# A change to a kernel

A Trainium2 kernel in raw Bass. Each change is traced through the code before it is run; then its result is given, and at the end why.

## The inputs

From the reference program:

~~~python
D_MODEL = 1024
BATCH = 1
SEQ = 256
DEPTH = 2
GRID_W = 64
CTX_LEN = 256
N_MIXERS = 3
Q_BLOCK = 128
ROPE_THETA = 10000.0
NORM_EPS = 1e-6
N_MOD = 6
MLA_HEADS = 8
MLA_Q_LORA = 512
MLA_KV_LORA = 256
MLA_NOPE = 128
MLA_ROPE = 64
MLA_V = 128
CONV_WIDTH = 3
CONV_DIM = D_MODEL
GQA_HEADS = 16
GQA_KV_HEADS = 8
GQA_HEAD_DIM = 128
MOE_GROUPS = 4
MOE_EXPERTS_PER_GROUP = 8
MOE_EXPERTS = MOE_GROUPS * MOE_EXPERTS_PER_GROUP
MOE_TOP_K = 2
MOE_FF = 512
MOE_BLOCK = 128
N_A_LAYERS = DEPTH // 2
N_B_LAYERS = DEPTH - N_A_LAYERS
RMS_EPS = 1e-6
GATED_NORM_EPS = 1e-5
SSM_EXPAND = 2
SSM_D_INNER = SSM_EXPAND * D_MODEL
SSM_HEAD_DIM = 64
SSM_N_HEADS = SSM_D_INNER // SSM_HEAD_DIM
SSM_N_GROUPS = 8
SSM_D_STATE = 128
SSM_CONV = 4
SSM_CHUNK = 128
SSM_CONV_DIM = SSM_D_INNER + 2 * SSM_N_GROUPS * SSM_D_STATE
SSM_IN_DIM = SSM_D_INNER + SSM_CONV_DIM + SSM_N_HEADS
ATT_PATTERNS = ((128, 1), (512, 4), (2048, 16))
ATT_N_GROUPS = len(ATT_PATTERNS)
ATT_HEAD_DIM = 128
def setup_inputs(seed=0):
    out = dict(first_inputs(seed))
    for name, value in second_inputs(seed + 1).items():
        if name != "x":
            out[name + "_2"] = value
    return out
def setup_inputs(seed=0):
    import zlib
    import numpy as np
    out = dict(_drawn_inputs(seed))
    spreads = {}
    factors = {'mla_g_q': 8.0,
     'mla_g_kv': 5.9,
     'a_norm_2': 3.796,
     'ssm_conv_b_2': 4.102,
     'ssm_d_2': 53.328,
     'ssm_norm_2': 5.718,
     'kv_norm_2': 8.0,
     'b_norm_2': 8.0,
     'ffn_norm_2': 5.367}
    for name, (base, spread) in spreads.items():
        noise = np.random.default_rng([zlib.crc32(name.encode()), seed]).standard_normal(out[name].shape)
        drawn = base * np.exp(spread * noise) if base else spread * noise
        out[name] = __import__('jax').numpy.asarray(drawn.astype(out[name].dtype))
    for name, factor in factors.items():
        out[name] = (out[name] * factor).astype(out[name].dtype)
    return out
~~~

## The kernel

This version passes the check below. Parts that the changes do not touch are left out, as marked.

~~~python
# ... lines 1 to 3 stand in the diff
from concourse import mybir
from concourse.alu_op_type import AluOpType as ALU
F32 = mybir.dt.float32
F32R = mybir.dt.float32r
I32 = mybir.dt.int32
U32 = mybir.dt.uint32
ACT = mybir.ActivationFunctionType
AX = mybir.AxisListType
P = 128
# ... lines 13 to 18 stand in the diff
CTX = 256
N_MOD = 6
# ... lines 21 to 23 left out
MLA_ROPE = 64
# ... lines 25 to 29 left out
GROUPS = 4
PER_GROUP = 8
EXPERTS = GROUPS * PER_GROUP
FF = 512
KF = FF // P
# ... lines 35 to 49 left out
ROPE_DIM = ATT_D // 4
# ... lines 51 to 57 left out
def column_layout():
    parts = [("cond", (KD, 2)), ("b_mod", (2, N_MOD * KD)), ("norm_mix", (2, KD)), ("norm_ffn", (2, KD)),
# ... lines 60 to 63 left out
    at, out = 0, {}
    for name, shape in parts:
# ... lines 66 to 68 left out
def row_layout():
    parts = [("route_bias_0", GROUPS + EXPERTS), ("route_bias_1", GROUPS + EXPERTS), ("first_4", GROUPS),
             ("first_8", PER_GROUP), ("count", P), ("dt_bias", HEADS), ("a_log", HEADS), ("d_skip", HEADS)]
    at, out = 0, {}
# ... lines 73 to 79 left out
class Signal:
    def __init__(self, sem, step=1):
        self.sem, self.step, self.n, self.values, self.known = sem, step, 0, {}, False
    def up(self, *key):
        self.n += self.step
        if key:
            self.mark(*key)
        return self.sem, self.step
    def mark(self, *key):
        assert self.known or key not in self.values, key
        assert not self.known or self.values[key] == self.n, key
        self.values[key] = self.n
    def at(self, *key):
        return self.sem, self.values[key] if self.known else 1
    def now(self):
        return self.sem, self.n
    def restart(self):
        self.n, self.known = 0, True
class Gate:
    def __init__(self, engine):
        self.engine, self.passed = engine, {}
    def wait_ge(self, sem, value):
        if value > self.passed.get(sem, 0):
            self.passed[sem] = value
            self.engine.wait_ge(sem, value)
# ... lines 105 to 113 left out
class Arena:
    def __init__(self, tensor, size, rounded):
        self.tensor, self.size, self.at, self.rounded = tensor, size, 0, rounded
    def take_twins(self, *shape):
        at = self.at
        plain = self.take(*shape)
        self.at = at
        return plain, self.take(*shape, tensor=self.rounded)
    def take_rounded(self, *shape):
        return self.take(*shape, tensor=self.rounded)
    def take(self, *shape, tensor=None):
        n = int(np.prod(shape))
        view = shaped((tensor or self.tensor)[:, self.at:self.at + n], shape)
        self.at += n
        assert self.at <= self.size, (self.at, self.size)
        return view
def shaped(view, shape):
    if len(shape) > 1:
        names = " ".join("abc"[:len(shape)])
        view = view.rearrange(f"p ({names}) -> p {names}", **dict(zip("abc", shape[:-1])))
    return view
def along(ap, n):
    return ap.unsqueeze(len(ap.shape)).broadcast_to([*ap.shape, n])
def across(ap, n, dim=1):
    shape = list(ap.shape)
    return ap.unsqueeze(dim).broadcast_to([*shape[:dim], n, *shape[dim:]])
class Banks:
    def __init__(self, psum, first):
        self.psum, self.first, self.table = psum, first, {}
        self.restart()
    def restart(self):
        self.turn, self.held, self.emptied = 0, set(), [self.first] * len(self.psum)
    def next(self, signal, *key):
        while self.turn in self.held:
            self.turn = (self.turn + 1) % len(self.psum)
        b, self.turn = self.turn, (self.turn + 1) % len(self.psum)
        (before, name), self.emptied[b], self.table[key] = self.emptied[b], (signal, key), b
        return self.psum[b], before.at(*name)
# ... lines 152 to 154 left out
        self.held.discard(self.table[key])
    def of(self, *key):
# ... lines 157 to 169 stand in the diff
        self.size = max(first + int(np.prod(shape)) for shape, first, *_ in pieces)
# ... lines 171 to 179 stand in the diff
        ring.landed[slot].mark(self.name)
    def landed(self):
        return self.ring.landed[self.number % RING].at(self.name)
    def cut(self, tensors, n=0):
        return [shaped(tensors[(self.number + n) % RING][:, first:first + int(np.prod(shape))], shape)
                for shape, first, *_ in self.pieces]
    def raw(self):
        return self.cut(self.ring.slots)
    def high(self):
        return self.cut(self.ring.rounded, 1)
    def low(self):
        return self.cut(self.ring.rounded)
# ... lines 192 to 198 stand in the diff
        ring, slot, n = self.ring, self.number % RING, self.size
        w.wait_ge(*self.k.act.at("high", self.name))
        e.tensor_tensor(ring.rounded[slot][:, 0:n].bitcast(F32R), ring.slots[slot][:, 0:n],
                        ring.rounded[(self.number + 1) % RING][:, 0:n], ALU.subtract
# ... lines 203 to 208 stand in the diff
        source = k.a["w_mod"][layer].rearrange("(k p) n -> p k n", p=P)
        self.chunks = {at: Chunk(k, ("w_mod", layer, at), ((KD, 512), 0, source[:, :, at * 512:(at + 1) * 512]), split=False)
                       for at in range(first, self.end)}
    def fetch(self, e, w, at):
        self.chunks[at].fetch(e, w)
    def open_tensor(self, e, w):
        k, key = self.k, ("mod", self.layer, self.first)
        _, emptied = k.banks.next(k.dve, *key)
        k.banks.hold(*key)
        w.wait_ge(*emptied)
    def step_tensor(self, e, w, at, turn=True):
        k, chunk = self.k, self.chunks[at]
        bank, emptied = k.banks.next(k.act, "mod row", self.layer, at)
        w.wait_ge(*emptied)
        w.wait_ge(*chunk.landed())
        (weights,) = chunk.raw()
        end = k.product(e, bank[0:2, :], lambda i: k.silu_cond[:, i, :], lambda i: weights[:, i, :], KD)
# ... lines 226 to 229 left out
    def turn_tensor(self, e, w, at):
        k, bank = self.k, self.k.banks.of("mod", self.layer, self.first)
# ... lines 232 to 235 left out
        end.then_inc(*k.pe.up("mod turn", self.layer, at))
# ... lines 237 to 239 left out
    def step_scalar(self, e, w, at):
        k = self.k
        w.wait_ge(*k.pe.at("mod row", self.layer, at))
        if at - 2 >= self.first:
            w.wait_ge(*k.pe.at("mod turn", self.layer, at - 2))
        bank = k.banks.of("mod row", self.layer, at)
        e.activation(self.row(at)[0:2, :], bank[0:2, :], ACT.Copy).then_inc(*k.act.up("mod row", self.layer, at))
    def close_vector(self, e, w):
        k, dve = self.k, self.k.dve
        tiles = slice(4 * self.first, 4 * self.end)
        bank = k.banks.of("mod", self.layer, self.first)
        out = bank[:, 2 * tiles.start:2 * tiles.stop].rearrange("p (m c) -> p m c", c=2)
        mod = k.mod[:, self.layer, :, :]
        w.wait_ge(*k.pe.at("mod turn", self.layer, self.end - 1))
        e.tensor_tensor(mod[:, tiles, :], out, along(k.col("b_mod")[:, self.layer, tiles], 2), ALU.add
                        ).then_inc(*dve.up("mod", self.layer, self.first))
        for which, (j, norm) in enumerate(((1, "norm_mix"), (4, "norm_ffn"))):
# ... lines 257 to 261 left out
class Squares:
    def __init__(self, k, name, T, buffers, per=1):
        self.k, self.name, self.T, self.buffers, self.per = k, name, T, buffers, per
# ... lines 265 to 270 left out
    def open_tensor(self, e, w):
        k = self.k
        _, emptied = k.banks.next(k.dve, "mean", self.name)
# ... lines 274 to 294 left out
class Kernel:
    def __init__(self, nc, ctx, a):
        self.nc, self.ctx, self.a = nc, ctx, a
        self.signals = []
        self.pe, self.act, self.dve, self.pool = (
            self.counted(n) for n in ("matmul_done", "scalar_done", "vector_done", "gpsimd_done"))
        self.constants = self.counted("constants_landed", 16)
        self.psum = [ctx.enter_context(nc.psum_tensor(f"bank_{i}", [P, BANK], F32)) for i in range(8)]
        self.banks = Banks(self.psum, (self.constants, ("constants",)))
        self.ring = Ring(self)
        self.layout, ncol = column_layout()
        self.row_at, nrow = row_layout()
        self.cols, self.rows = self.sb("cols", [P, ncol]), self.sb("rows", [P, nrow])
        self.mats = self.sb("mats", [P, len(MATS), P])
        self.X = self.sb("residual", [P, KD, SEQ + CTX])
        self.A, self.A_rounded = self.twins("normed", [P, KD, SEQ + CTX])
        self.rstd = self.sb("rstd", [P, SEQ + CTX])
        self.mod = self.sb("mod", [P, 2, N_MOD * KD, 2])
        self.gain = self.sb("gain", [P, 2, 2, KD, 2])
        self.silu_cond = self.sb("silu_cond", [P, KD, 2])
        self.arena_size = 17600
        self.arena_tensor, self.arena_rounded = self.twins("arena", [P, self.arena_size])
    def counted(self, name, step=1):
        self.signals.append(Signal(self.ctx.enter_context(self.nc.semaphore(name)), step))
        return self.signals[-1]
    def sb(self, name, shape, dt=F32):
        return self.ctx.enter_context(self.nc.sbuf_tensor(name, shape, dt))
    def twins(self, name, shape):
        at = -(-self.nc.sbuf_base // 32) * 32
# ... lines 324 to 328 left out
        at, shape = self.layout[name]
        return shaped(self.cols[:, at:at + int(np.prod(shape))], shape)
    def row(self, name):
        at, n = self.row_at[name]
# ... lines 333 to 349 left out
    def turn(self, e, out, in_, rows=P):
        return e.transpose(out, in_, self.mats[0:rows, 0, 0:rows])
    def product3(self, e, w, out, weights, values, n_k, ready, tiles=None, weights_move=False, start=True, stop=True):
# ... lines 353 to 363 left out
    def linear3_tensor(self, e, w, chunk, tag, first, n, values, n_k, T, empties, tiles=None, after=None):
        pe, (high,), (low,) = self.pe, chunk.high(), chunk.low()
# ... lines 366 to 378 left out
        bank, emptied = self.banks.next(self.dve, "mean", name)
# ... lines 380 to 402 left out
            e.tensor_tensor(low(k).bitcast(F32R), value(k), high(k), ALU.subtract).then_inc(*self.dve.up(tag, "low", k))
# ... lines 404 to 415 left out
        halves = [(c, slice(c * SEQ, (c + 1) * SEQ)) for c in range(T // SEQ)]
# ... lines 417 to 451 left out
    def __init__(self, k):
        self.k = k
# ... lines 454 to 471 left out
def k_flat(view):
    return view.rearrange("p a b -> p (a b)")
# ... lines 474 to 477 left out
        ar = k.arena()
        self.CQ = ar.take(4, T)
        ar.at = 0
        self.S = [ar.take(BANK) for _ in range(4)]
# ... lines 482 to 489 left out
        self.raw = self.KN[:, 0, :]
# ... lines 491 to 495 left out
        self.first = Modulation(k, 0, 0, 4, lambda at: early[at % 2])
# ... lines 497 to 519 left out
        self.turned = k.rstd[:, 0:SEQ]
    def probs(self, h):
        banks, T = self.k.banks, self.T
# ... lines 523 to 526 left out
        for at in range(3):
# ... lines 528 to 533 left out
        for chunk in self.w_uq:
# ... lines 535 to 537 left out
        for at in range(7, 12):
            self.rest.fetch(e, w, at)
        for chunk in self.w_o:
# ... lines 541 to 543 left out
        pe, act, dve, banks = k.pe, k.act, k.dve, k.banks
        self.first.open_tensor(e, w)
        k.mean_tensor(e, w, "mla in", k.A, KD, T, D)
        for at in range(4):
# ... lines 548 to 551 left out
        high, low = self.w_dkv.high(), self.w_dkv.low()
# ... lines 553 to 573 left out
        for c, chunk in enumerate(self.w_uq):
# ... lines 575 to 652 left out
        parts = (lambda i: self.O_high[:, i, :]), (lambda i: self.O_low[:, i, :])
# ... lines 654 to 657 left out
        for n, chunk in enumerate(self.w_o):
# ... lines 659 to 663 left out
        pe, act, dve, banks = k.pe, k.act, k.dve, k.banks
        for at, n, view in ((0, SEQ, self.cos), (SEQ, SEQ, self.sin), (2 * SEQ, P, self.rot)):
# ... lines 666 to 670 left out
        for at in range(3):
# ... lines 672 to 739 left out
        pe, act, dve, pool, banks = k.pe, k.act, k.dve, k.pool, k.banks
# ... lines 741 to 754 left out
        for buf, n_k, name, gain in ((self.CQ, 4, "cq", "g_q"), (self.CKV, 2, "ckv", "g_kv")):
# ... lines 756 to 771 left out
            e.tensor_tensor(src[:, 0:SEQ], src[:, 0:SEQ], self.turned[:, :], ALU.add).then_inc(*dve.up("turned", name))
        rotate("k", self.raw, act.at("ckv", 2))
        half = MLA_ROPE
# ... lines 775 to 825 left out
class Moe:
    def __init__(self, k, layer, T, cap, before):
        self.k, self.layer, self.T, self.cap, self.before, a = k, layer, T, cap, before, k.a
# ... lines 829 to 831 left out
        self.y_rows = k.nc.dram_tensor(f"y_rows_{layer}", [n_blocks * EXPERTS * cap, D], F32, kind="Internal").ap()
        self.router = k.counted(f"router_landed_{layer}", 16)
        self.rows_out = [k.counted(f"rows_stored_{layer}_{j}", 16) for j in range(2)]
        self.y_out = [k.counted(f"y_stored_{layer}_{j}", 16) for j in range(2)]
# ... lines 836 to 840 left out
        ar = k.arena()
# ... lines 842 to 858 left out
        self.ep, self.e_bias, self.e_sc, self.eq8 = (ar.take(NT, PER_GROUP) for _ in range(4))
        self.hot = [ar.take(NT, PER_GROUP) for _ in range(2)]
        self.both = ar.take(NT, EXPERTS)
        self.ranks, self.loads, self.most = ar.take(NT, EXPERTS), ar.take(EXPERTS), ar.take(1)
# ... lines 863 to 895 stand in the diff
        pe, act, dve, pool, banks = k.pe, k.act, k.dve, k.pool, k.banks
# ... lines 897 to 905 left out
        bank, emptied = banks.next(dve, key, "logits")
# ... lines 907 to 914 left out
        for t in range(NT):
            for half in range(2):
# ... lines 917 to 920 left out
                end.then_inc(*pe.up(key, "row", t, half))
        fill(2, 5)
        bank, emptied = banks.next(dve, key, "ranks")
# ... lines 924 to 935 left out
        bank, emptied = banks.next(dve, key, "index")
        w.wait_ge(*emptied)
        w.wait_ge(*dve.at(key, "slots"))
        self.index_tensor(e, bank).then_inc(*pe.up(key, "index"))
# ... lines 940 to 982 stand in the diff
        def sum_after(t):
            if t >= 0:
                self.squares.tokens_tensor(e, w, t, slice(t * P, (t + 1) * P), t == SEQ // P - 1)
        for t in range(NT):
            for half in range(2):
# ... lines 988 to 992 left out
                end.then_inc(*pe.up(key, "out", t, half))
# ... lines 994 to 1007 left out
    def turned_tensor(self, e, bank, j, lo, hi):
        cap = self.cap
        for i in range(lo, hi):
            end = self.k.turn(e, bank[:, (i - lo) * cap:(i - lo + 1) * cap],
                              self.xe[0:cap, j, :].rearrange("c (p k) -> c k p", k=KD)[:, i, :], cap)
        return end
    def gate_tensor(self, e, bank, weights, j):
        cap = self.cap
        for n in range(KF):
            end = self.k.product(e, bank[:, n * cap:(n + 1) * cap],
                                 lambda i: weights[:, i, :].rearrange("p (f n) -> p n f", n=KF)[:, n, :],
                                 lambda i: self.xt[:, j, i * cap:(i + 1) * cap], KD)
        return end
    def down_tensor(self, e, bank, n, h, v, start=True, stop=False):
        for i in range(KF):
            end = e.matmul(bank[0:self.cap, :], self.h_tile(h, i).bitcast(F32R),
                           v[:, i, n * 512:(n + 1) * 512].bitcast(F32R), start=start and i == 0, stop=stop and i == KF - 1)
        return end
    def scalar(self, e, w):
        k, layer, T, NT, cap, key = self.k, self.layer, self.T, self.NT, self.cap, self.key
        pe, act, dve, pool, banks = k.pe, k.act, k.dve, k.pool, k.banks
# ... lines 1029 to 1047 left out
        for t in range(NT):
            if t >= 2:
                w.wait_ge(*self.rows_out[t % 2].at(t - 2))
            for half in range(2):
                w.wait_ge(*pe.at(key, "row", t, half))
                e.activation(self.rows[:, t % 2, half * 512:(half + 1) * 512], banks.of(key, "row", t, half)[:, :], ACT.Copy
                             ).then_inc(*act.up(key, "row", t, half))
# ... lines 1055 to 1057 left out
            w.wait_ge(*dve.at(key, "shifted", name))
            e.activation(x, x, ACT.Exp).then_inc(*act.up(key, "exp", name))
# ... lines 1060 to 1087 stand in the diff
        for t in range(SEQ // P):
# ... lines 1089 to 1098 stand in the diff
        k.meet(w, self.before)
        for i in range(KD):
            for c in range(T // SEQ):
                cols = slice(c * SEQ, (c + 1) * SEQ)
# ... lines 1103 to 1163 left out
        bank = banks.of(key, "ranks")
# ... lines 1165 to 1196 left out
        dve.mark(key, "slots")
        w.wait_ge(*pool.at(key, "index zero"))
        w.wait_ge(*pe.at(key, "index"))
# ... lines 1200 to 1229 stand in the diff
        for t, pair in enumerate(self.ga):
            w.wait_ge(*self.back[t].at("both"))
# ... lines 1232 to 1235 left out
            for half in range(2):
                bank, c = banks.of(key, "out", t, half), t * P // SEQ
                w.wait_ge(*pe.at(key, "out", t, half))
# ... lines 1239 to 1243 left out
                dve.mark(key, "out", t, half)
        k.mean_vector(e, w, ("moe", layer), SEQ, NORM_EPS)
        k.root_vector(e, w, ("moe", layer), SEQ)
        dve.mark("end", key)
    def slot_vector(self, e, j, t, n):
# ... lines 1249 to 1257 stand in the diff
    def gpsimd(self, e, w):
        k, layer, T, NT, cap, key = self.k, self.layer, self.T, self.NT, self.cap, self.key
        pe, act, dve, pool, banks = k.pe, k.act, k.dve, k.pool, k.banks
        k.meet(w, self.before)
        e.memset(self.index, 0).then_inc(*pool.up(key, "index zero"))
        w.wait_ge(*dve.at(key, "index"))
        for t in (NT - 2, NT - 1):
# ... lines 1265 to 1277 stand in the diff
            offset = bass.IndirectOffsetOnAxis(ap=self.dest[j][:, t:t + 1].bitcast(U32), axis=0)
            return e.indirect_dma_start(out=self.ga[t][j], out_offset=None, in_=source, in_offset=offset)
        for t in range(NT):
            for j in range(2):
                step = self.back[t].up()
                with e.If(over > 0):
                    fetch_rows(self.y_rows, t, j).then_inc(*step)
                with e.Else():
                    fetch_rows(self.y_rows[0:EXPERTS * cap, :], t, j).then_inc(*step)
            self.back[t].mark("both")
# ... lines 1288 to 1294 stand in the diff
        e.wait_ge(*self.y_out[1].at(last))
        e.wait_ge(*self.gathered[0].at(last - 1))
        e.wait_ge(*self.gathered[1].at(last))
# ... lines 1298 to 1303 left out
    def more_count(self, name, it, off):
        n, turns = self.n_blocks - 1, len(self.turns)
# ... lines 1306 to 1308 left out
    def more_end(self, e, it):
        turns = len(self.turns)
        e.wait_ge(*self.more_count("matmul", it, turns + 4))
        e.wait_ge(*self.more_count("scalar", it, 4))
        e.wait_ge(*self.more_count("vector", it, turns + 4))
# ... lines 1314 to 1318 left out
    def more_views(self):
        ring = self.k.ring
        shape = lambda v, n_k: v[:, :].rearrange("p (k n) -> p k n", k=n_k)
        views = [shape(ring.slots[0], KD), shape(ring.slots[1], KD), shape(ring.slots[2], KF)]
        return views, shape(ring.rounded[2], KF)
    def more_sync(self, e, w):
# ... lines 1325 to 1327 left out
        views, _ = self.more_views()
        with e.If(self.more_flag(e) > 0):
            self.more_begin(e)
            self.more_ready(e)
            with e.Fori(0, self.n_blocks - 1, 1) as n:
                with e.Fori(0, EXPERTS, 1) as x:
                    e.wait_ge(*self.more_count("matmul", n * EXPERTS + x, 0))
                    for view, source in zip(views, (self.gate, self.up, self.down)):
                        e.dma_start(view, source[bass.ds(x, 1)].rearrange("x p k n -> p (x k) n")
                                    ).then_inc(self.more["landed"].sem, 16)
            e.wait_ge(*self.more_count("matmul", (self.n_blocks - 1) * EXPERTS, 0))
    def more_tensor(self, e):
        if isinstance(e, Count):
            return
        more, psum, turns = self.more, self.k.psum, len(self.turns)
        views, low = self.more_views()
# ... lines 1344 to 1367 left out
    def more_scalar(self, e):
        if isinstance(e, Count):
            return
        more, psum, cap, turns = self.more, self.k.psum, self.cap, len(self.turns)
        views, _ = self.more_views()
# ... lines 1373 to 1396 left out
        more, psum, cap, turns = self.more, self.k.psum, self.cap, len(self.turns)
        views, low = self.more_views()
# ... lines 1399 to 1433 left out
        more, cap = self.more, self.cap
# ... lines 1435 to 1449 left out
    def __init__(self, k, before):
        self.k, self.before, a = k, before, k.a
        ar = k.arena()
        self.C, self.V = ar.take(KD, SEQ), ar.take(2, SEQ + 2)
        (self.Z, self.Z_low), self.Z_high = ar.take_twins(KD, SEQ), ar.take_rounded(KD, SEQ)
        order = [part * D + half for half in (0, 512) for part in (1, 2, 0)]
        self.w_in = [k.weights(("conv in", n), a["conv_w_in"][0], KD, n, 512) for n in order]
        self.w_out = [k.weights(("conv out", n), a["conv_w_out"][0], KD, n * 512, 512) for n in range(2)]
        self.x_parts = k.parts_of_A()
        self.squares = Squares(k, "conv out", SEQ, [k.rstd[:, 0:SEQ], k.rstd[:, SEQ:]])
        self.tiles = [((first // P) // KD, (first // P) % KD) for first in order]
# ... lines 1461 to 1465 left out
        for chunk in self.w_in + self.w_out:
# ... lines 1467 to 1469 left out
        act, dve, banks = k.act, k.dve, k.banks
        k.meet(w, self.before)
        for chunk, (part, first) in zip(self.w_in, self.tiles):
# ... lines 1473 to 1475 left out
        parts = (lambda i: self.Z_high[:, i, :]), (lambda i: self.Z_low[:, i, :])
# ... lines 1477 to 1480 left out
        for n, chunk in enumerate(self.w_out):
# ... lines 1482 to 1486 left out
        pe, act, dve, banks, taps = k.pe, k.act, k.dve, k.banks, k.col("conv_w")
# ... lines 1488 to 1493 left out
        for n, (part, first) in enumerate(self.tiles):
# ... lines 1495 to 1514 left out
        pe, act, dve, pool, banks, taps = k.pe, k.act, k.dve, k.pool, k.banks, k.col("conv_w")
# ... lines 1516 to 1523 left out
        for n, (part, first) in enumerate(self.tiles):
# ... lines 1525 to 1557 left out
    def __init__(self, k, before):
        self.k, self.before = k, before
        ar = k.arena()
        self.squares = Squares(k, "between", SEQ, [ar.take(SEQ), ar.take(SEQ)])
# ... lines 1562 to 1590 left out
        self.k, self.before, a = k, before, k.a
        self.NC = NC = SEQ // CHUNK
        self.mask_landed = k.counted("ssm_mask_landed", 16)
        ar = k.arena()
# ... lines 1595 to 1625 left out
        for chunk in self.w_z + self.w_xbc + [self.w_dt] + self.w_out:
# ... lines 1627 to 1629 left out
        pe, act, dve, pool, banks = k.pe, k.act, k.dve, k.pool, k.banks
        k.meet(w, self.before)
        for n, chunk in enumerate(self.w_z):
# ... lines 1633 to 1960 left out
    def __init__(self, k, layer, before):
        self.k, self.layer, self.before, self.key, a = k, layer, before, ("ffn", layer), k.a
        ar = k.arena()
        self.pad = FFN_CONV - 1
        (self.H, self.H_low), self.H_high = ar.take_twins(KFF, SEQ), ar.take_rounded(KFF, SEQ)
        self.PB, self.acc = ar.take(4, 2, SEQ + self.pad), ar.take(4, 2, SEQ)
        w_up = a["ffn_w_up_2"][layer].rearrange("(k p) (j n) -> p k j n", p=P, j=2)
        self.w_up = [Chunk(k, ("ffn up", layer, n), ((KD, 256), 0, w_up[:, :, 0, n * 256:(n + 1) * 256]),
                           ((KD, 256), KD * 256, w_up[:, :, 1, n * 256:(n + 1) * 256])) for n in range(KFF // 2)]
        w_down = a["ffn_w_down_2"][layer].rearrange("(k p) n -> p k n", p=P)
        self.down = [(0, KFF % 4)] + [(f, 4) for f in range(KFF % 4, KFF, 4)]
        self.w_down = [Chunk(k, ("ffn down", layer, n), ((n_k, D), 0, w_down[:, first:first + n_k, :]))
                       for n, (first, n_k) in enumerate(self.down)]
        self.x_parts = k.parts_of_A()
        self.squares = Squares(k, ("ffn out", layer), SEQ, [k.rstd[:, 0:SEQ], k.rstd[:, SEQ:]])
# ... lines 1976 to 2372 left out
class Finish:
    def __init__(self, k, before):
        self.k, self.before = k, before
        self.stored = k.counted("result_stored", 16)
# ... lines 2377 to 2380 left out
    def scalar(self, e, w):
        k = self.k
        w.wait_ge(*k.dve.at("final 2"))
        e.dma_start(k.a["y"].rearrange("(k p) t -> p k t", p=P), k.A[:, :, 0:SEQ]).then_inc(*self.stored.up("result"))
        w.wait_ge(*self.stored.at("result"))
    def vector(self, e, w):
# ... lines 2387 to 2393 left out
        w.wait_ge(*self.stored.at("result"))
    def gpsimd(self, e, w):
        w.wait_ge(*self.stored.at("result"))
def build(nc, a):
    with ExitStack() as ctx:
# ... lines 2399 to 2431 left out
            program(Count())
# ... lines 2433 to 2439 stand in the diff
            block.scalar(scalar)
# ... lines 2441 to 2445 left out
def _constants():
# ... lines 2447 to 2461 left out
    half = MLA_ROPE // 4
# ... lines 2463 to 2466 left out
    half = ROPE_DIM // 2
# ... lines 2468 to 2477 left out
def _vectors(v):
    f = np.float32
    tiles = lambda x: np.moveaxis(x.reshape(*x.shape[:-1], -1, P), -1, 0)
    taps = lambda x: np.moveaxis(tiles(x), -2, -1)
    parts = {"cond": np.stack([tiles(v["c"][0]), tiles(v["c_ctx"])], -1), "b_mod": tiles(v["b_mod"]),
# ... lines 2483 to 2515 left out
~~~

## The check

Each version is built for the chip and then run in the instruction-level simulator with its race detector on. The run must end, and the outputs must be finite and agree with the reference within bounds. A version can fail by a data race, a semaphore race, a deadlock, NaN or inf, wrong values, a read of memory that it has not written, or a refusal by the build. The simulator fills memory that was never written with NaN and refuses most reads of bytes that still belong to an earlier tile. The race detector takes semaphore waits and drains, with what follows from them, as order. Queue order serves between TensorE's matmuls and transposes, except in the row-tile case below; on another engine it does not order a compute instruction's write after an earlier compute instruction's read, whatever the distance. It also counts as data races, when nothing orders them, two engines on one PSUM bank and 32-partition quadrant, reads included; two matmuls from different row tiles of one tiling mode into one bank and quadrant; and two Pool instructions in which different Q7 cores both read or both write the same 16 partitions, the cores being counted from each operand's start partition. A wait on an engine's compute instruction covers its earlier compute instructions. Most reads of SBUF or PSUM bytes last written under another tensor's name are refused, padding included.

## Change 1, to the kernel above

~~~diff
--- before.py
+++ after.py
@@ -1,3 +1,4 @@
+import itertools
 from contextlib import ExitStack
 import numpy as np
 import concourse.bass as bass
@@ -13,6 +14,8 @@
 BANK = 512
 SLOT = 4096
 RING = 6
+HALF = SLOT // 2
+RAW = 8
 D = 1024
 KD = D // P
 SEQ = 256
@@ -157,13 +160,20 @@
         return self.psum[self.table[key]]
 class Ring:
     def __init__(self, k):
-        self.k, self.number = k, 0
+        self.k = k
         self.slots, self.rounded = zip(*[k.twins(f"ring_{i}", [P, SLOT]) for i in range(RING)])
         self.landed = [k.counted(f"ring_landed_{i}", 16) for i in range(RING)]
-    def freed(self, number):
-        if number < RING:
-            return self.k.constants.at("constants")
-        return self.k.pe.at("free", number - RING)
+        self.half_landed = [k.counted(f"half_landed_{i}", 16) for i in range(RAW)]
+        self.restart()
+    def restart(self):
+        self.number, self.half, self.freed = 0, 0, [(self.k.constants, ("constants",))] * RING
+        self.halves = {}
+    def close_halves(self):
+        for area in sorted(self.halves, key=lambda n: self.halves[n][1][1]):
+            self.freed[area // 2] = self.halves[area]
+        self.halves = {}
+    def half_of(self, tensors, area):
+        return tensors[area // 2][:, (area % 2) * HALF:(area % 2 + 1) * HALF]
 class Chunk:
     def __init__(self, k, name, *pieces, split=True):
         self.k, self.ring, self.name, self.pieces, self.split = k, k.ring, name, pieces, split
@@ -171,9 +181,13 @@
         self.number = 0
     def fetch(self, e, w):
         ring = self.ring
-        self.number, ring.number = ring.number, ring.number + (2 if self.split else 1)
+        self.number = ring.number
         slot = self.number % RING
-        w.wait_ge(*ring.freed(self.number))
+        signal, key = ring.freed[slot]
+        w.wait_ge(*signal.at(*key))
+        for n in range(2 if self.split else 1):
+            self.before, ring.freed[ring.number % RING] = ring.freed[ring.number % RING], (self.k.pe, ("free", ring.number))
+            ring.number += 1
         for shape, first, source, *part in self.pieces:
             view = shaped(ring.slots[slot][:, first:first + int(np.prod(shape))], shape)
             e.dma_start(part[0](view) if part else view, source).then_inc(*ring.landed[slot].up())
@@ -192,7 +206,8 @@
     def round_scalar(self, e, w):
         ring, n = self.ring, self.size
         w.wait_ge(*self.landed())
-        w.wait_ge(*ring.freed(self.number + 1))
+        signal, key = self.before
+        w.wait_ge(*signal.at(*key))
         e.activation(ring.rounded[(self.number + 1) % RING][:, 0:n].bitcast(F32R), ring.slots[self.number % RING][:, 0:n],
                      ACT.Copy).then_inc(*self.k.act.up("high", self.name))
     def rest_vector(self, e, w):
@@ -203,6 +218,44 @@
                         ).then_inc(*self.k.dve.up("low", self.name))
     def ready(self):
         return self.k.act.at("high", self.name), self.k.dve.at("low", self.name)
+class Half:
+    def __init__(self, k, name, n_k, source):
+        self.k, self.ring, self.name, self.n_k, self.source, self.number = k, k.ring, name, n_k, source, 0
+    def shaped(self, view):
+        return view.rearrange("p (k n) -> p k n", k=self.n_k)
+    def fetch(self, e, w):
+        ring, pe = self.ring, self.k.pe
+        self.number, ring.half = ring.half, ring.half + 1
+        self.raw, self.high = self.number % RAW, RAW + self.number % (2 * RING - RAW)
+        fresh, fresh_high = (self.raw // 2, self.raw), (self.high // 2, self.high)
+        signal, key = self.freed(fresh)
+        self.signal_high, self.key_high = self.freed(fresh_high)
+        self.set_freed(fresh, "half free")
+        self.set_freed(fresh_high, "half high free")
+        w.wait_ge(*signal.at(*key))
+        e.dma_start(self.shaped(ring.half_of(ring.slots, self.raw)), self.source
+                    ).then_inc(*ring.half_landed[self.raw].up(self.name))
+    def freed(self, place):
+        return self.ring.halves.get(place[1], self.ring.freed[place[0]])
+    def set_freed(self, place, what):
+        self.ring.halves[place[1]] = (self.k.pe, (what, self.number))
+    def round_scalar(self, e, w):
+        ring = self.ring
+        w.wait_ge(*ring.half_landed[self.raw].at(self.name))
+        w.wait_ge(*self.signal_high.at(*self.key_high))
+        if self.key_high[0] == "half high free":
+            w.wait_ge(*self.k.dve.at("half low", self.key_high[1]))
+        e.activation(ring.half_of(ring.rounded, self.high).bitcast(F32R), ring.half_of(ring.slots, self.raw), ACT.Copy
+                     ).then_inc(*self.k.act.up("half high", self.number))
+    def rest_vector(self, e, w):
+        ring = self.ring
+        w.wait_ge(*self.k.act.at("half high", self.number))
+        e.tensor_tensor(ring.half_of(ring.rounded, self.raw).bitcast(F32R), ring.half_of(ring.slots, self.raw),
+                        ring.half_of(ring.rounded, self.high), ALU.subtract).then_inc(*self.k.dve.up("half low", self.number))
+    def parts(self):
+        ring = self.ring
+        return (self.shaped(ring.half_of(ring.rounded, self.high)).bitcast(F32R),
+                self.shaped(ring.half_of(ring.rounded, self.raw)).bitcast(F32R))
 class Modulation:
     def __init__(self, k, layer, first, steps, row):
         self.k, self.layer, self.first, self.end, self.row = k, layer, first, first + steps, row
@@ -863,33 +916,42 @@
         self.tmp, self.step = ar.take(NT, EXPERTS), ar.take(NT)
         self.slot, self.named = ar.take(2, NT * cap), ar.take(2, NT * EXPERTS)
         keep = ar.at
-        self.xe, self.xt = ar.take(2, D), ar.take(2, KD * cap)
-        self.yb, self.act_h = ar.take(2, D), ar.take(KF * cap)
+        self.xe, self.yb = ar.take(2, D), ar.take(2, D)
+        spare = ar.at
+        self.xt_high, self.xt_low = ar.take_rounded(KD, cap), ar.take_rounded(KD, cap)
+        self.h = ar.take(FF)
+        self.ht_high, self.ht_low = ar.take_rounded(KF, cap), ar.take_rounded(KF, cap)
+        ar.at = spare
+        self.xt, self.act_h = ar.take(2, KD * cap), ar.take(KF * cap)
         self.h_high, self.h_low = ar.take_rounded(KF * cap), ar.take_rounded(KF * cap)
-        self.w_high = ar.take_rounded(KF, D)
+        self.w_high = k.A_rounded[:, :, :].rearrange("p k t -> p (k t)").rearrange("p (k n) -> p k n", k=KF)
         ar.at = keep
         self.ga = [[ar.take(D) for _ in range(2)] for _ in range(NT)]
         self.squares = Squares(k, ("moe", layer), SEQ, [ar.take(KD, P), ar.take(KD, P)])
         self.gate, self.up = (a[n][layer].rearrange("x (p k) n -> x p k n", p=P) for n in ("moe_w_gate", "moe_w_up"))
         self.down = a["moe_w_down"][layer].rearrange("x (p k) n -> x p k n", p=P)
-        self.chunks = []
+        self.gates, self.ups, self.downs = [], [], []
         for x in range(EXPERTS):
-            self.chunks.append([Chunk(k, (name, layer, x), (shape, 0, view[x]), split=False) for name, view, shape in (
-                ("gate", self.gate, (KD, FF)), ("up", self.up, (KD, FF)), ("down", self.down, (KF, D)))])
+            for name, view, n_k, to in (("gate", self.gate, KD // 2, self.gates), ("up", self.up, KD // 2, self.ups),
+                                        ("down", self.down, KF // 2, self.downs)):
+                to.append([Half(k, (name, layer, x, half), n_k, view[x][:, half * n_k:(half + 1) * n_k, :])
+                           for half in range(2)])
+        self.halves = []
+        for x in range(EXPERTS + 1):
+            self.halves += self.gates[x] + self.ups[x] if x < EXPERTS else []
+            self.halves += self.downs[x - 1] if x else []
         self.per_bank = min(KD, BANK // cap)
         self.turns = [(lo, min(KD, lo + self.per_bank)) for lo in range(0, KD, self.per_bank)]
         self.key = ("moe", layer)
-    def low(self, chunk):
-        return chunk.low()[0]
     def h_tile(self, h, i):
         return h[:, i * self.cap:(i + 1) * self.cap]
     def sync(self, e, w):
         if self.ahead:
             for at in range(12):
                 self.ahead.fetch(e, w, at)
-        for chunks in self.chunks:
-            for chunk in chunks:
-                chunk.fetch(e, w)
+        for half in self.halves:
+            half.fetch(e, w)
+        self.k.ring.close_halves()
         self.more_sync(e, w)
     def tensor(self, e, w):
         k, layer, T, NT, cap, key = self.k, self.layer, self.T, self.NT, self.cap, self.key
@@ -940,43 +1002,66 @@
         fill(10, 2)
         if self.ahead:
             self.ahead.close_tensor(e, w)
-        def turned(x):
-            for n, (lo, hi) in enumerate(self.turns):
+        def turn_x(x):
+            for n in range(2):
                 bank, emptied = banks.next(dve, key, "xt", x, n)
                 w.wait_ge(*emptied)
                 w.wait_ge(*self.gathered[x % 2].at(x))
-                self.turned_tensor(e, bank, x % 2, lo, hi).then_inc(*pe.up(key, "xt", x, n))
-            pe.mark(key, "turned", x)
-        def gate_up(x):
-            for which, (name, owner) in enumerate((("gate", act), ("up", dve))):
-                chunk = self.chunks[x][which]
-                bank, emptied = banks.next(owner, key, name, x)
-                w.wait_ge(*emptied)
-                w.wait_ge(*chunk.landed())
-                w.wait_ge(*dve.at(key, "xt", x))
-                self.gate_tensor(e, bank, chunk.raw()[0], x % 2).then_inc(*pe.up(key, name, x))
-                pe.mark("free", chunk.number)
+                self.turned_tensor(e, bank, x % 2, 4 * n, 4 * n + 4).then_inc(*pe.up(key, "xt", x, n))
+        def turn_h(x):
+            bank, emptied = banks.next(dve, key, "ht", x)
+            w.wait_ge(*emptied)
+            w.wait_ge(*dve.at(key, "h", x))
+            h = self.h[0:cap, :].rearrange("c (p k) -> c k p", k=KF)
+            for i in range(KF):
+                end = k.turn(e, bank[:, i * cap:(i + 1) * cap], h[:, i, :], cap)
+            end.then_inc(*pe.up(key, "ht", x))
+        def passes(half, outs, first, high, low, x_low, start, stop):
+            number, (w_high, w_low) = half.number, half.parts()
+            cuts = [(out, i, n) for n, out in enumerate(outs) for i in range(half.n_k)]
+            w.wait_ge(*act.at("half high", number))
+            for out, i, n in cuts:
+                e.matmul(out, high[:, first + i, :].bitcast(F32R), w_high[:, i, n * 512:(n + 1) * 512],
+                         start=start and i == 0, stop=False)
+            w.wait_ge(*x_low)
+            for out, i, n in cuts:
+                end = e.matmul(out, low[:, first + i, :].bitcast(F32R), w_high[:, i, n * 512:(n + 1) * 512], start=False,
+                               stop=False)
+            end.then_inc(*pe.up("half high free", number))
+            w.wait_ge(*dve.at("half low", number))
+            for out, i, n in cuts:
+                end = e.matmul(out, high[:, first + i, :].bitcast(F32R), w_low[:, i, n * 512:(n + 1) * 512], start=False,
+                               stop=stop and i == half.n_k - 1)
+            end.then_inc(*pe.up("half free", number))
+        def gate_up(x, name, halves, owner, event):
+            bank, emptied = banks.next(owner, key, event, x)
+            w.wait_ge(*emptied)
+            w.wait_ge(*act.at(key, "xt high", x))
+            for n, half in enumerate(halves):
+                passes(half, [bank[0:cap, :]], n * half.n_k, self.xt_high, self.xt_low, dve.at(key, "xt", x, 1), n == 0, n == 1)
+            pe.mark(key, name, x)
         def down(x):
-            chunk = self.chunks[x][2]
-            low = self.low(chunk)
-            w.wait_ge(*act.at(key, "h high", x))
+            outs = []
             for n, owner in enumerate((dve, act)):
                 bank, emptied = banks.next(owner, key, "y", x, n)
                 w.wait_ge(*emptied)
-                self.down_tensor(e, bank, n, self.h_high, self.w_high)
-                w.wait_ge(*dve.at(key, "low", x))
-                end = self.down_tensor(e, bank, n, self.h_high, low, start=False)
-                if n == 1:
-                    end.then_inc(*pe.up("free", chunk.number))
-                w.wait_ge(*dve.at(key, "h low", x))
-                self.down_tensor(e, bank, n, self.h_low, self.w_high, start=False, stop=True
-                                 ).then_inc(*pe.up(key, "y", x, n))
-        turned(0)
-        for x in range(EXPERTS):
-            gate_up(x)
+                outs.append(bank[0:cap, :])
+            w.wait_ge(*act.at(key, "ht high", x))
+            for n, half in enumerate(self.downs[x]):
+                passes(half, outs, n * half.n_k, self.ht_high, self.ht_low, dve.at(key, "ht", x), n == 0, n == 1)
+            pe.mark(key, "y", x)
+        turn_x(0)
+        for x in range(EXPERTS + 1):
+            if x < EXPERTS:
+                gate_up(x, "gate", self.gates[x], act, "silu")
+            if x:
+                turn_h(x - 1)
+            if x < EXPERTS:
+                gate_up(x, "up", self.ups[x], dve, "h")
             if x + 1 < EXPERTS:
-                turned(x + 1)
-            down(x)
+                turn_x(x + 1)
+            if x:
+                down(x - 1)
         w.wait_ge(*dve.at(key, "flag"))
         self.more_tensor(e)
         self.squares.open_tensor(e, w)
@@ -1060,28 +1145,56 @@
         fill(2, 5)
         fill(7, 3)
         fill(10, 2)
+        splits = iter(self.halves)
+        def split(n):
+            for _ in range(n):
+                for half in itertools.islice(splits, 1):
+                    half.round_scalar(e, w)
+        def turn_x(x):
+            for n in range(2):
+                w.wait_ge(*pe.at(key, "xt", x, n))
+                e.activation(self.xt_high[:, 4 * n:4 * n + 4, :].bitcast(F32R), self.turned_view(banks.of(key, "xt", x, n), 4),
+                             ACT.Copy).then_inc(*act.up(key, "xt high", x, n))
+            act.mark(key, "xt high", x)
+        def turn_h(x):
+            w.wait_ge(*pe.at(key, "ht", x))
+            e.activation(self.ht_high.bitcast(F32R), self.turned_view(banks.of(key, "ht", x), KF), ACT.Copy
+                         ).then_inc(*act.up(key, "ht high", x))
+        def silu(x):
+            w.wait_ge(*pe.at(key, "gate", x))
+            if x:
+                w.wait_ge(*pe.at(key, "ht", x - 1))
+            e.activation(self.h[0:cap, :], banks.of(key, "silu", x)[0:cap, :], ACT.Silu).then_inc(*act.up(key, "silu", x))
+        def result(x):
+            w.wait_ge(*pe.at(key, "y", x))
+            if x >= 2:
+                w.wait_ge(*self.y_out[x % 2].at(x - 2))
+            e.activation(self.yb[0:cap, x % 2, 512:], banks.of(key, "y", x, 1)[0:cap, :], ACT.Copy
+                         ).then_inc(*act.up(key, "y", x, 1))
         def store(x):
             w.wait_ge(*dve.at(key, "y", x, 0))
             w.wait_ge(*act.at(key, "y", x, 1))
-            e.dma_start(self.y_rows[x * cap:(x + 1) * cap, :], self.yb[0:cap, x % 2, :]
-                        ).then_inc(*self.y_out[x % 2].up(x))
-        for x in range(EXPERTS):
-            j, chunk = x % 2, self.chunks[x][2]
-            w.wait_ge(*chunk.landed())
+            e.dma_start(self.y_rows[x * cap:(x + 1) * cap, :], self.yb[0:cap, x % 2, :]).then_inc(*self.y_out[x % 2].up(x))
+        turn_x(0)
+        split(3)
+        for x in range(EXPERTS + 1):
+            if x >= 2:
+                result(x - 2)
+            split(1)
+            if x >= 2:
+                store(x - 2)
+            split(1)
             if x:
-                w.wait_ge(*pe.at(key, "y", x - 1, 1))
-            self.down_scalar(e, chunk).then_inc(*act.up(key, "high", x))
-            w.wait_ge(*pe.at(key, "gate", x))
+                turn_h(x - 1)
+            split(2)
+            if x + 1 < EXPERTS:
+                turn_x(x + 1)
+            if x < EXPERTS:
+                silu(x)
             if x:
-                w.wait_ge(*dve.at(key, "h low", x - 1))
-            e.activation(self.act_h, banks.of(key, "gate", x)[:, 0:KF * cap], ACT.Silu).then_inc(*act.up(key, "gate", x))
-            w.wait_ge(*dve.at(key, "h", x))
-            e.activation(self.h_high.bitcast(F32R), self.act_h, ACT.Copy).then_inc(*act.up(key, "h high", x))
-            w.wait_ge(*pe.at(key, "y", x, 1))
-            if x >= 2:
-                w.wait_ge(*self.y_out[j].at(x - 2))
-            e.activation(self.yb[0:cap, j, 512:], banks.of(key, "y", x, 1)[0:cap, :], ACT.Copy).then_inc(*act.up(key, "y", x, 1))
-            store(x)
+                split(2)
+        result(EXPERTS - 1)
+        store(EXPERTS - 1)
         w.wait_ge(*dve.at(key, "flag"))
         self.more_scalar(e)
         self.then.prepare_scalar(e, w)
@@ -1089,10 +1202,8 @@
             self.squares.square_scalar(e, w, t, k.X[:, :, t * P:(t + 1) * P], dve.at(key, "out", t, 1))
         k.root_scalar(e, w, ("moe", layer), SEQ)
         act.mark("end", key)
-    def down_scalar(self, e, chunk):
-        n = KF * D
-        return e.activation(self.w_high.rearrange("p k n -> p (k n)").bitcast(F32R),
-                            k_flat(chunk.raw()[0]), ACT.Copy)
+    def turned_view(self, bank, n):
+        return bank[:, 0:n * self.cap].rearrange("p (k c) -> p k c", k=n)
     def vector(self, e, w):
         k, layer, T, NT, cap, key = self.k, self.layer, self.T, self.NT, self.cap, self.key
         pe, act, dve, pool, banks = k.pe, k.act, k.dve, k.pool, k.banks
@@ -1200,30 +1311,47 @@
         e.tensor_copy(self.index[0:cap, 0:EXPERTS], banks.of(key, "index")[0:cap, 0:EXPERTS]).then_inc(*dve.up(key, "index"))
         if self.ahead:
             self.ahead.close_vector(e, w)
-        def turned(x):
-            for n, (lo, hi) in enumerate(self.turns):
-                w.wait_ge(*pe.at(key, "xt", x, n))
-                e.tensor_copy(self.xt[:, x % 2, lo * cap:hi * cap], banks.of(key, "xt", x, n)[:, 0:(hi - lo) * cap]
-                              ).then_inc(*dve.up(key, "xt", x, n))
-            dve.mark(key, "xt", x)
-        turned(0)
-        for x in range(EXPERTS):
-            j, chunk = x % 2, self.chunks[x][2]
-            w.wait_ge(*act.at(key, "high", x))
-            self.down_vector(e, chunk).then_inc(*dve.up(key, "low", x))
+        splits = iter(self.halves)
+        def split(n):
+            for _ in range(n):
+                for half in itertools.islice(splits, 1):
+                    half.rest_vector(e, w)
+        def turn_x(x):
+            for n in range(2):
+                tiles = slice(4 * n, 4 * n + 4)
+                w.wait_ge(*act.at(key, "xt high", x, n))
+                e.tensor_tensor(self.xt_low[:, tiles, :].bitcast(F32R), self.turned_view(banks.of(key, "xt", x, n), 4),
+                                self.xt_high[:, tiles, :], ALU.subtract).then_inc(*dve.up(key, "xt", x, n))
+        def turn_h(x):
+            w.wait_ge(*act.at(key, "ht high", x))
+            e.tensor_tensor(self.ht_low.bitcast(F32R), self.turned_view(banks.of(key, "ht", x), KF), self.ht_high, ALU.subtract
+                            ).then_inc(*dve.up(key, "ht", x))
+        def gated(x):
             w.wait_ge(*pe.at(key, "up", x))
-            w.wait_ge(*act.at(key, "gate", x))
-            e.tensor_tensor(self.act_h, self.act_h, banks.of(key, "up", x)[:, 0:KF * cap], ALU.mult
+            w.wait_ge(*act.at(key, "silu", x))
+            e.tensor_tensor(self.h[0:cap, :], self.h[0:cap, :], banks.of(key, "h", x)[0:cap, :], ALU.mult
                             ).then_inc(*dve.up(key, "h", x))
-            dve.mark(key, "up", x)
-            w.wait_ge(*act.at(key, "h high", x))
-            e.tensor_tensor(self.h_low.bitcast(F32R), self.act_h, self.h_high, ALU.subtract).then_inc(*dve.up(key, "h low", x))
+        def result(x):
+            w.wait_ge(*pe.at(key, "y", x))
+            if x >= 2:
+                w.wait_ge(*self.y_out[x % 2].at(x - 2))
+            e.tensor_copy(self.yb[0:cap, x % 2, 0:512], banks.of(key, "y", x, 0)[0:cap, :]).then_inc(*dve.up(key, "y", x, 0))
+        turn_x(0)
+        split(3)
+        for x in range(EXPERTS + 1):
+            if x >= 2:
+                result(x - 2)
+            split(2)
+            if x:
+                turn_h(x - 1)
+            split(2)
             if x + 1 < EXPERTS:
-                turned(x + 1)
-            w.wait_ge(*pe.at(key, "y", x, 0))
-            if x >= 2:
-                w.wait_ge(*self.y_out[j].at(x - 2))
-            e.tensor_copy(self.yb[0:cap, j, 0:512], banks.of(key, "y", x, 0)[0:cap, :]).then_inc(*dve.up(key, "y", x, 0))
+                turn_x(x + 1)
+            if x < EXPERTS:
+                gated(x)
+            if x:
+                split(2)
+        result(EXPERTS - 1)
         w.wait_ge(*dve.now())
         self.more_vector(e)
         self.then.prepare_vector(e, w)
@@ -1249,9 +1377,6 @@
         count, cap = self.k.row("count"), self.cap
         return e.tensor_scalar(self.slot[:, j, t * cap:(t + 1) * cap], count[:, 0:cap], float(n * cap),
                                self.pos[j][:, t:t + 1], ALU.add, ALU.is_equal)
-    def down_vector(self, e, chunk):
-        return e.tensor_tensor(k_flat(self.low(chunk)).bitcast(F32R), k_flat(chunk.raw()[0]), k_flat(self.w_high),
-                               ALU.subtract)
     def gather(self, e, j, index, source):
         offset = bass.IndirectOffsetOnAxis(ap=index.bitcast(U32), axis=0)
         return e.indirect_dma_start(out=self.xe[0:self.cap, j, :], out_offset=None, in_=source, in_offset=offset)
@@ -1265,13 +1390,13 @@
             w.wait_ge(*self.rows_out[t % 2].at(t))
         for x in range(EXPERTS):
             if x >= 2:
-                w.wait_ge(*pe.at(key, "turned", x - 2))
+                w.wait_ge(*pe.at(key, "xt", x - 2, 1))
             self.gather(e, x % 2, self.index[0:cap, x:x + 1], self.f_rows).then_inc(*self.gathered[x % 2].up(x))
         w.wait_ge(*self.y_out[0].at(EXPERTS - 2))
         w.wait_ge(*self.y_out[1].at(EXPERTS - 1))
         w.wait_ge(*dve.at(key, "flag"))
         w.wait_ge(*dve.at(key, "y", EXPERTS - 1, 0))
-        w.wait_ge(*pe.at(key, "y", EXPERTS - 1, 1))
+        w.wait_ge(*pe.at(key, "y", EXPERTS - 1))
         w.wait_ge(*act.at(key, "y", EXPERTS - 1, 1))
         over = self.more_gpsimd(e)
         def fetch_rows(source, t, j):
@@ -1288,7 +1413,7 @@
         pool.mark("end", key)
     def more_begin(self, e):
         k, key, last = self.k, self.key, EXPERTS - 1
-        e.wait_ge(*k.pe.at(key, "y", last, 1))
+        e.wait_ge(*k.pe.at(key, "y", last))
         e.wait_ge(*k.act.at(key, "y", last, 1))
         e.wait_ge(*k.dve.at(key, "y", last, 0))
         e.wait_ge(*self.y_out[0].at(last - 1))
@@ -2433,7 +2558,7 @@
         for signal in k.signals:
             signal.restart()
         k.banks.restart()
-        k.ring.number = 0
+        k.ring.restart()
         with nc.Block() as block:
             block.sync(sync)
             block.tensor(tensor)
~~~

### Trace

1. Hunks in order.
- `itertools`, `HALF = 2048`, `RAW = 8` are added.
- `Ring` gets eight semaphores `half_landed_i`, a per-slot `freed` table, a `halves` table and `close_halves`.
- `Chunk.fetch` and `round_scalar` take their waits from that table.
- New `Half`: raw areas 0..7 (slots 0..3), high areas 8..11 (slots 4, 5), low written over raw.
- Moe buffers: `xt_high`, `xt_low`, `h`, `ht_high`, `ht_low` overlay the overflow buffers; `w_high` moves into `A_rounded`.
- Tensor, scalar and vector programs are software-pipelined, with tokens now the stationary operand.
- `down_scalar`, `down_vector` and `low` go; Pool and `more_begin` waits are renamed; `ring.restart()` replaces the reset.

2. Sizes. A gate half is 4 x 512 = 2048 columns and a down half 2 x 1024 = 2048, both `HALF`. `A_rounded` holds 8 x 512 = 4096 columns per partition, and `w_high` needs 4 x 1024 = 4096. The arena loses 4096 columns of `w_high`, while `h` adds 512 and the parts a few multiples of `cap`. Four tiles of `cap` fit one bank for `cap` up to 128. Space closes.

3. Layout. Gate weights use `(p k)` with k=8, matching `turned_tensor`. The down weight row is p*4+k, and `turn_h` views `h` as `"c (p k) -> c k p"` with k=4, so tile i holds the same features. The gate output is `[cap, 512]` in natural order. The second half uses `first = n * half.n_k`, so 4+i or 2+i. Values agree.

4. Accumulation. For `down`, two banks open; `start and i == 0` is true once per bank in the first half, and the second half passes False. The Trainium skill's PSUM page makes the first-matmul flag clear a whole bank on the written quadrants, and each group has its own bank. Nothing clears another group's bits.

5. Raw area lifetime. Half 8 reuses area 0 and waits for `half free` 0. PE raises that after waiting for `half high` 0 and `half low` 0, so the ACT read and the DVE overwrite are ordered before the DMA. The area's `half_landed` is next incremented only after ACT's old wait, by the same chain. Each area has its own semaphore, so two transfers never share one in flight.

6. High area lifetime. Half 4 reuses area 8. ACT waits `half high free` 0, and the added line `w.wait_ge(*self.k.dve.at("half low", self.key_high[1]))` covers DVE's read by half 0. PE raises `half high free` after both passes using `w_high`; the third uses `w_low`. Closed inside the loop.

7. Does `close_halves` keep that DVE wait? Number 189 is in area 9, 191 in area 11. So `freed[4]` becomes `half high free` 189 and `freed[5]` that of 191, with no `half low`. DVE splits run 3, then 4 at x=0, then 6 per trip: before x=32 all 192 are done, so `ht` 31, which PE awaits before high free 191, covers 191. For 189, DVE reaches 188 before `turn_h(30)` and does 189 after it, so PE's high free 189 does not cover DVE's read. A later DMA into slot 4 is loose if it comes first.

8. Who fetches into slot 4 next? Slot 2 holds areas 4 and 5, with `freed[2] = half free 189`, which does cover it; slots 3 and 5 cover it too. A queue starting at slot 0, 1, 2, 3 or 5 therefore passes a covering wait before its DMA reaches slot 4. Only a start at slot 4 exposes it. The two modulations before the first end take 24 numbers, 0 mod 6, and split chunks take two each; the MLA chunk lists are left out. With seven split chunks there the start is slot 2, with eight it is slot 4. From slot 2, the eight conv chunks add 16 and the next start is slot 0, if no other fetch intervenes. The deciding lines are left out, so a risk stays. When slot 4 is the rounded half of a chunk, ACT writes it after `store(31)` waited for DVE, which covers it.

9. Progress on ACT. Rounds 0..2, then 3..6 at x=0: round 6 needs high free 2, from `up(0)`, which needs highs 2 and 3 and lows 0..2, all reachable. At x=1 ACT does 7, 8, then `turn_h(0)`, which needs PE's `gate(1)` on 4, 5 and DVE's `gated(0)`. It does 9, 10, `turn_x(2)`, `silu(1)`, then 11, 12, where high free 8 needs `down(0)` with `ht high` 0 already issued. At x=2 `result(0)` needs halves 8, 9, split by both engines. Round 14 needs high free 10, from `gate(2)`. Each later trip shifts by 6; at x=32 `islice` is exhausted and only results remain. No cycle.

10. Banks. Seven are taken per trip: silu, ht, h, xt, xt, y, y. With eight banks, `ht(x)` reuses silu(x)'s, `xt(x+2,0)` reuses h(x)'s, `y(x,1)` reuses y(x-1,0)'s. All are emptied by earlier items. In xt and ht banks DVE waits for ACT's read, and reuse waits for DVE, so no two engines meet.

11. SBUF operands. ACT rewrites `xt_high` for x+1 after `pe xt x+1`, issued behind `up(x)`, and the TensorE page says matmuls complete in order. That chain also holds DVE's `xt` x read. `silu(x)` waits `pe ht x-1`, after PE's read of `h`. `turn_h(x)` is behind `down(x-1)`. `xe` is regathered after `pe xt x-2, 1`. `yb` halves wait `y_out` of x-2.

12. Names. DVE reads `xt_high` and the ring's high area under their rounded names, as ACT wrote them; raw is read under `slots` before the low overwrites it. In the overflow, `w_high` over `A_rounded` runs after PE's row transposes.

13. Counting pass. `self.before` and `raw` are set only in `fetch`, so sync must be counted first; the unique `("free", number)` marks already require that. Restart resets `half` too. Operands: ACT and DVE read PSUM, PE reads SBUF, legal.

14. Weighing. The loop's order, banks and values close. The riskiest access is the first DMA into slot 4 after the experts, closed by `half free` 189 on slot 2 unless the queue starts at slot 4. The printed lines show no certain fault, so a pass is the forecast, with a data race as the alternative.

Verdict before the run: it passes the check (chance of passing: 73 in 100).

### Result

The version passed the check. It also gave the right result on a Trainium2 chip.

## Why change 1 passed

A near version failed with a data race:

~~~text
RaceCondition: Single-core race (core 0)
WRITE(ring_4_rounded_53) without proper synchronization with prior op READ(ring_4_rounded_53) which is DVE instruction #338, but this WRITE is only synchronized with DVE instructions through #337.
Prior Instruction I-20561 : DVE TensorTensor wait:S[scalar_done]>=177 out=[dt.float32r@ring_0_rounded_49_set:[[4096, 128], [1, 2048]]] in=[dt.float32@ring_0_set:[[4096, 128], [1, 2048]], dt.float32@ring_4_rounded_53_set:[[4096, 128], [1, 2048]]] op=AluOpType.subtract  update:S[vector_done]++1
[cut]
~~~

From that version to this one:

~~~diff
--- before.py
+++ after.py
@@ -244,4 +244,6 @@
         w.wait_ge(*ring.half_landed[self.raw].at(self.name))
         w.wait_ge(*self.signal_high.at(*self.key_high))
+        if self.key_high[0] == "half high free":
+            w.wait_ge(*self.k.dve.at("half low", self.key_high[1]))
         e.activation(ring.half_of(ring.rounded, self.high).bitcast(F32R), ring.half_of(ring.slots, self.raw), ACT.Copy
                      ).then_inc(*self.k.act.up("half high", self.number))
~~~

The easiest place to break is the reuse of a high area. Half 0 rounds into area 8, in slot 4. DVE reads that area to form the low part, and half 4's ACT copy overwrites it.

PE's signal does not cover the DVE read. In `passes`, `end.then_inc(*pe.up("half high free", number))` is issued before `w.wait_ge(*dve.at("half low", number))`. Up to there `passes` waits only for `half high` and `x_low`, and nothing PE waited for before half 0 covers its DVE read. The kept order is `w.wait_ge(*self.k.dve.at("half low", self.key_high[1]))` in `round_scalar`.

The near version lacks exactly these two lines. Its message names a WRITE of `ring_4_rounded_53` against a DVE subtract that reads it and writes `ring_0_rounded_49_set`, which fits half 0. The writer is not named and is likely half 4's ACT copy. DVE #338 is then likely half 0's subtract, and #337 the preceding `xt_low` subtract of `turn_x(0)`, the last DVE instruction that PE's `x_low` wait covers.

The deciding rule comes from the code and the message: a semaphore raised by a compute instruction orders that engine's earlier compute instructions, but of other engines' work only what its raiser had waited for, with what follows from those waits. The near version on a chip: not run.

The trace in hindsight. Step 6 decided it: the added wait covers half 0's DVE read before half 4 writes area 8.

Step 9 is false twice. "from `up(0)`, which needs highs 2 and 3 and lows 0..2": high free 2 is raised before PE waits for high 3 or low 2, so PE needs highs 0..2 and lows 0 and 1; low 2 is ACT's own added wait. "only results remain": at x=32 both engines also run `turn_h(31)`, and ACT stores. The no-cycle finding stands.

Step 14 calls the later slot 4 DMA riskiest; the run pair points to step 6. Steps 8 and 12 rest partly on left-out lines. The pass settles step 8's slot 4 doubt for the checker; the chip gave only a right result.

To carry over. When a change splits a buffer's release into an early and a late signal, list every other engine that reads the buffer and check that the raiser of the early signal had already waited for each; otherwise the next writer needs a wait that covers that reader, its own or through another signal.
